# Final RMS norm and output store: gain multiply moved ahead of the statistics, with the row scaling split between the vector and scalar engines

A Trainium2 kernel in raw Bass, reviewed for correctness before it was run.

## The reference

~~~python
import math
import jax, jax.numpy as jnp
from jax import lax
import numpy as np
D_MODEL = 1024
BATCH = 1
SEQ = 256
DEPTH = 1
BLOCK = 128
A_GROUPS = 4
A_GROUP_DIM = 128
A_WIDTH = A_GROUPS * A_GROUP_DIM
B_HEADS = 4
B_QK_DIM = 64
B_V_DIM = 2 * B_QK_DIM
B_QK_WIDTH = B_HEADS * 2 * B_QK_DIM
B_WIDTH = B_HEADS * B_V_DIM
C_HEADS = 8
C_HEAD_DIM = 64
C_WIDTH = C_HEADS * C_HEAD_DIM
N_BRANCHES = 3
GATE_WIDTH = N_BRANCHES * D_MODEL
IN_SPLITS = (A_WIDTH, A_WIDTH, B_QK_WIDTH, B_QK_WIDTH, B_WIDTH, C_WIDTH, C_WIDTH, C_WIDTH, GATE_WIDTH)
IN_WIDTH = 2 * A_WIDTH + 2 * B_QK_WIDTH + B_WIDTH + 3 * C_WIDTH + GATE_WIDTH
N_EXPERTS = 16
N_GROUPS = 4
EXPERTS_PER_GROUP = N_EXPERTS // N_GROUPS
TOP_K = 2
D_FF_EXPERT = 512
EPS = 1e-6
kernel_name = "hybrid_gated_gmlp_diffattn_stickbreak_groupmoe"
def rms_norm(x, g):
    xf = x.astype(jnp.float32)
    y = xf * lax.rsqrt(jnp.mean(xf * xf, axis=-1, keepdims=True) + EPS)
    return (y * g.astype(jnp.float32)).astype(x.dtype)
def alibi_slopes(n):
    start = 2.0 ** (-8.0 / n)
    return jnp.asarray([start ** (i + 1) for i in range(n)], dtype=jnp.float32)
def chunked_spatial_gating(u, v, w_s, b_s, g_v):
    bsz, seq, _ = u.shape
    u = jax.nn.gelu(u)
    v = rms_norm(jax.nn.gelu(v), g_v)
    vc = v.reshape(bsz, seq // BLOCK, BLOCK, A_GROUPS, A_GROUP_DIM)
    causal = jnp.tril(jnp.ones((BLOCK, BLOCK), dtype=bool))
    w = jnp.where(causal[None], w_s, 0).astype(v.dtype)
    mixed = jnp.einsum('gts,bcsgd->bctgd', w, vc) + b_s.T.astype(v.dtype)[None, None, :, :, None]
    return u * mixed.reshape(bsz, seq, A_WIDTH)
def diff_attention(q, k, v, lam, slopes):
    bsz, seq = q.shape[:2]
    nb = seq // BLOCK
    scale = B_QK_DIM ** -0.5
    qb = jnp.moveaxis(q.reshape(bsz, nb, BLOCK, B_HEADS, 2, B_QK_DIM), 1, 0)
    key_pos = jnp.arange(seq)
    def one_block(args):
        qblk, i = args
        q_pos = i * BLOCK + jnp.arange(BLOCK)
        dist = (q_pos[:, None] - key_pos[None, :]).astype(jnp.float32)
        s = jnp.einsum('bqhmd,bkhmd->bhmqk', qblk, k).astype(jnp.float32) * scale
        s = s - slopes[None, :, None, None, None] * dist
        s = jnp.where(dist >= 0, s, -jnp.inf)
        p = jax.nn.softmax(s, axis=-1)
        a = p[:, :, 0] - lam * p[:, :, 1]
        return jnp.einsum('bhqk,bkhe->bqhe', a.astype(v.dtype), v)
    out = lax.map(one_block, (qb, jnp.arange(nb)))
    return jnp.moveaxis(out, 0, 1).reshape(bsz, seq, B_HEADS, B_V_DIM)
def stick_breaking_attention(q, k, v):
    bsz, seq = q.shape[:2]
    nb = seq // BLOCK
    scale = C_HEAD_DIM ** -0.5
    qb = jnp.moveaxis(q.reshape(bsz, nb, BLOCK, C_HEADS, C_HEAD_DIM), 1, 0)
    key_pos = jnp.arange(seq)
    def one_block(args):
        qblk, i = args
        q_pos = i * BLOCK + jnp.arange(BLOCK)
        strict = q_pos[:, None] > key_pos[None, :]
        z = jnp.einsum('bqhd,bkhd->bhqk', qblk, k).astype(jnp.float32) * scale
        log_beta = jax.nn.log_sigmoid(z)
        log_keep = jnp.where(strict, log_beta - z, 0.0)
        after = lax.cumsum(log_keep, axis=3, reverse=True) - log_keep
        a = jnp.where(strict, jnp.exp(log_beta + after), 0.0)
        return jnp.einsum('bhqk,bkhd->bqhd', a.astype(v.dtype), v)
    out = lax.map(one_block, (qb, jnp.arange(nb)))
    return jnp.moveaxis(out, 0, 1).reshape(bsz, seq, C_WIDTH)
def hybrid_mixer(xn, w_in, w_s, b_s, g_v, diff_lambda, subln_g, w_up_a, w_up_b, w_up_c, w_out, lambda_init):
    bsz, seq, _ = xn.shape
    proj = xn @ w_in
    points, acc = [], 0
    for width in IN_SPLITS[:-1]:
        acc += width
        points.append(acc)
    ua, va, qb, kb, vb, qc, kc, vc, gl = jnp.split(proj, points, axis=-1)
    y_a = chunked_spatial_gating(ua, va, w_s, b_s, g_v)
    lamp = diff_lambda.astype(jnp.float32)
    lam = jnp.exp(jnp.sum(lamp[0] * lamp[1])) - jnp.exp(jnp.sum(lamp[2] * lamp[3])) + lambda_init
    o_b = diff_attention(qb.reshape(bsz, seq, B_HEADS, 2, B_QK_DIM),
                         kb.reshape(bsz, seq, B_HEADS, 2, B_QK_DIM),
                         vb.reshape(bsz, seq, B_HEADS, B_V_DIM),
                         lam, alibi_slopes(B_HEADS))
    y_b = (rms_norm(o_b, subln_g) * (1.0 - lambda_init)).reshape(bsz, seq, B_WIDTH)
    y_c = stick_breaking_attention(qc.reshape(bsz, seq, C_HEADS, C_HEAD_DIM),
                                   kc.reshape(bsz, seq, C_HEADS, C_HEAD_DIM),
                                   vc.reshape(bsz, seq, C_HEADS, C_HEAD_DIM))
    g = jax.nn.sigmoid(gl.reshape(bsz, seq, N_BRANCHES, D_MODEL))
    merged = g[:, :, 0] * (y_a @ w_up_a) + g[:, :, 1] * (y_b @ w_up_b) + g[:, :, 2] * (y_c @ w_up_c)
    return merged @ w_out
def grouped_moe(xn, router_w, router_bias, w1, w3, w2):
    bsz, seq, d = xn.shape
    xt = xn.reshape(-1, d)
    aff = jax.nn.sigmoid((xt @ router_w).astype(jnp.float32))
    sel = aff + router_bias.astype(jnp.float32)
    grouped = sel.reshape(-1, N_GROUPS, EXPERTS_PER_GROUP)
    group_score = lax.top_k(grouped, TOP_K)[0].sum(-1)
    best = jnp.argmax(group_score, axis=-1)
    cand = jnp.take_along_axis(grouped, best[:, None, None], axis=1)[:, 0]
    _, local = lax.top_k(cand, TOP_K)
    idx = best[:, None] * EXPERTS_PER_GROUP + local
    w = jnp.take_along_axis(aff, idx, axis=1)
    w = w / jnp.sum(w, axis=-1, keepdims=True)
    gate = jnp.sum(jax.nn.one_hot(idx, N_EXPERTS, dtype=jnp.float32) * w[..., None], axis=1)
    h = jax.nn.silu(jnp.einsum('td,edf->tef', xt, w1)) * jnp.einsum('td,edf->tef', xt, w3)
    h = h * gate[:, :, None].astype(h.dtype)
    y = jnp.einsum('tef,efd->td', h, w2)
    return y.reshape(bsz, seq, d)
def setup_inputs(seed: int = 0) -> dict:
    key = jax.random.key(seed)
    ks = jax.random.split(key, 20)
    f32 = jnp.float32
    resid = (2 * DEPTH) ** -0.5
    nrm = lambda k, shape, s: jax.random.normal(k, shape, dtype=f32) * s
    return {
        "x": nrm(ks[0], (BATCH, SEQ, D_MODEL), 1.0),
        "norm_mix_gain": 1.0 + nrm(ks[1], (DEPTH, D_MODEL), 0.02),
        "w_in": nrm(ks[2], (DEPTH, D_MODEL, IN_WIDTH), D_MODEL ** -0.5),
        "gmlp_w_s": nrm(ks[3], (DEPTH, A_GROUPS, BLOCK, BLOCK), BLOCK ** -0.5),
        "gmlp_b_s": 1.0 + nrm(ks[4], (DEPTH, A_GROUPS, BLOCK), 0.02),
        "gmlp_v_gain": 1.0 + nrm(ks[5], (DEPTH, A_WIDTH), 0.02),
        "diff_lambda": nrm(ks[6], (DEPTH, 4, B_QK_DIM), 0.1),
        "diff_subln_gain": 1.0 + nrm(ks[7], (DEPTH, B_V_DIM), 0.02),
        "w_up_a": nrm(ks[8], (DEPTH, A_WIDTH, D_MODEL), A_WIDTH ** -0.5),
        "w_up_b": nrm(ks[9], (DEPTH, B_WIDTH, D_MODEL), B_WIDTH ** -0.5),
        "w_up_c": nrm(ks[10], (DEPTH, C_WIDTH, D_MODEL), C_WIDTH ** -0.5),
        "w_out": nrm(ks[11], (DEPTH, D_MODEL, D_MODEL), D_MODEL ** -0.5 * resid),
        "norm_ffn_gain": 1.0 + nrm(ks[12], (DEPTH, D_MODEL), 0.02),
        "router_w": nrm(ks[13], (D_MODEL, N_EXPERTS), D_MODEL ** -0.5),
        "router_bias": nrm(ks[14], (N_EXPERTS,), 0.01),
        "moe_w1": nrm(ks[15], (DEPTH, N_EXPERTS, D_MODEL, D_FF_EXPERT), D_MODEL ** -0.5),
        "moe_w3": nrm(ks[16], (DEPTH, N_EXPERTS, D_MODEL, D_FF_EXPERT), D_MODEL ** -0.5),
        "moe_w2": nrm(ks[17], (DEPTH, N_EXPERTS, D_FF_EXPERT, D_MODEL), D_FF_EXPERT ** -0.5 * resid),
        "final_gain": 1.0 + nrm(ks[18], (D_MODEL,), 0.02),
    }
def reference(x, norm_mix_gain, w_in, gmlp_w_s, gmlp_b_s, gmlp_v_gain, diff_lambda, diff_subln_gain,
              w_up_a, w_up_b, w_up_c, w_out, norm_ffn_gain, router_w, router_bias,
              moe_w1, moe_w3, moe_w2, final_gain):
    for l in range(DEPTH):
        lambda_init = 0.8 - 0.6 * math.exp(-0.3 * l)
        h = x + hybrid_mixer(rms_norm(x, norm_mix_gain[l]), w_in[l], gmlp_w_s[l], gmlp_b_s[l], gmlp_v_gain[l],
                             diff_lambda[l], diff_subln_gain[l], w_up_a[l], w_up_b[l], w_up_c[l], w_out[l],
                             lambda_init)
        x = h + grouped_moe(rms_norm(h, norm_ffn_gain[l]), router_w, router_bias,
                            moe_w1[l], moe_w3[l], moe_w2[l])
    return rms_norm(x, final_gain)
_drawn_inputs = setup_inputs
def setup_inputs(seed=0):
    import zlib
    import numpy as np
    out = dict(_drawn_inputs(seed))
    spreads = {}
    factors = {'norm_mix_gain': 2.781,
     'gmlp_b_s': 19.294,
     'gmlp_v_gain': 27.903,
     'final_gain': 24.51,
     'diff_lambda': 5.671,
     'diff_subln_gain': 64.0,
     'norm_ffn_gain': 8.0,
     'router_bias': 4.012}
    for name, (base, spread) in spreads.items():
        noise = np.random.default_rng([zlib.crc32(name.encode()), seed]).standard_normal(out[name].shape)
        drawn = base * np.exp(spread * noise) if base else spread * noise
        out[name] = __import__('jax').numpy.asarray(drawn.astype(out[name].dtype))
    for name, factor in factors.items():
        out[name] = (out[name] * factor).astype(out[name].dtype)
    return out
~~~

## The kernel before

This version passed the check below.

Parts that the change does not touch are left out, as marked.

~~~python
from contextlib import ExitStack
import concourse.bass as bass
import concourse.mybir as mybir
F32 = mybir.dt.float32
F32R = mybir.dt.float32r
I32 = mybir.dt.int32
ALU = mybir.AluOpType
ACT = mybir.ActivationFunctionType
AX = mybir.AxisListType
P = 128
EPS = 1e-6
LAMBDA_INIT = 0.8 - 0.6
MASKED = -1e30
def trunk(nc, x, norm_mix_gain, w_in, gmlp_w_s, gmlp_b_s, gmlp_v_gain, diff_lambda, diff_subln_gain,
          w_up_a, w_up_b, w_up_c, w_out, norm_ffn_gain, router_w, router_bias,
          moe_w1, moe_w3, moe_w2, final_gain, out):
    T, D = x.shape[1], x.shape[2]
    TT, KD = T // P, D // P
    NG = gmlp_w_s.shape[1]
    AW = NG * P
    BH, BQ = 4, 64
    CH, CD = 8, 64
    E = router_w.shape[1]
    EG = 4
    NGR = E // EG
    F = moe_w1.shape[3]
    KF = F // P
    PAIRS = E // 2
    J = 64
    STRIP = P // 4
    ROWS = 2 * P
    STRIPS = ((0, 0, 1, 1), (0, 0, 0, 1))
    FIRST, LEFT = 4, E - 4
    MAIN = 1 + LEFT // 4
    ROUNDS = 16
    W3 = 3 * P
    B_SCALE, C_SCALE = BQ ** -0.5, CD ** -0.5
    SLOPES = [(2.0 ** (-8.0 / BH)) ** (i + 1) for i in range(BH)]
    RING, MIX_RING, HI_RING = 8, 4, 4
    W1_SLOTS, W2_SLOTS, W3_SLOTS = ((7, 6), (2, 4)), (5, 1), ((0, 3), (8, 9))
    CW = 512
    UA, VA, QB, KB, VB, QC, KC, VC = range(8)
    PROJ = [QB, KB, VB, QC, KC, VC, VA, UA]
    BRANCHES = [("B", 10, w_up_b), ("C", 12, w_up_c), ("A", 8, w_up_a)]
    w_in_v = w_in[0].rearrange("(k p) n -> p k n", p=P)
    w_out_v = w_out[0].rearrange("(k p) n -> p k n", p=P)
    BY_ROWS = (VA, VB, VC)
# ... lines 48 to 52 left out
    NC = len(chunks)
    HALF = CW // 2
    NQ = 2 * len(PROJ)
    SETS = 2 * len(BRANCHES)
    OUT0 = NQ + 3 * SETS
    NU = OUT0 + 4
# ... lines 59 to 74 left out
    TIMELINE = [("proj", (0, 0)), ("proj", (0, 1)), ("proj", (1, 0)), ("proj", (1, 1)), ("ws_turn", 0),
# ... lines 76 to 101 left out
    with ExitStack() as ctx:
        def sb(name, shape, dt=F32):
            return ctx.enter_context(nc.sbuf_tensor(name, shape, dt))
        def sem(name):
            return ctx.enter_context(nc.semaphore(name))
        base = (nc.sbuf_base + 31) // 32 * 32
        ring_slab = sb("ring_slab", [P, RING * 4096 + 8192 + 4 * D + 2 * AW + 2 * 4096])
        SLOT = 4096 * 4
# ... lines 110 to 120 left out
        WORK = RING * SLOT
# ... lines 122 to 132 left out
        LATE = V + 8 * AW
# ... lines 134 to 195 left out
        YA, XA, XB, YB, ROUNDS_ROW = range(5)
# ... lines 197 to 199 left out
        bank = ctx.enter_context(nc.psum_tensor("bank", [P, 8, 512], F32))
        PJ, UP, SC, TR, OV = 0, 2, 4, 6, 7
# ... lines 202 to 205 left out
        ld_x = [sem(f"ld_x{a}") for a in range(TT)]
        ld_gain, ld_small, ld_ws, ld_final, first_half = (
            sem(n) for n in ("ld_gain", "ld_small", "ld_ws", "ld_final", "first_half"))
        consts_pool, consts_dve = sem("consts_pool"), sem("consts_dve")
        ident_ready, rw_scaled = sem("ident_ready"), sem("rw_scaled")
        pool_step = sem("pool_step")
        ws_masked = sem("ws_masked")
        bias_scaled, bias_masked = sem("bias_scaled"), sem("bias_masked")
        act_stat, dve_stat = sem("act_stat"), sem("dve_stat")
        head_mean, head_rs, head_diag = sem("head_mean"), sem("head_rs"), sem("head_diag")
        gain_turned, gain_ready = sem("gain_turned"), sem("gain_ready")
        turned = sem("turned")
        turn_taken_a, turn_taken_d = sem("turn_taken_a"), sem("turn_taken_d")
        ws_turned, wsT_ready = sem("ws_turned"), sem("wsT_ready")
        w_hi_first, w_hi_ready, w_lo_ready = sem("w_hi_first"), sem("w_hi_ready"), sem("w_lo_ready")
        y_hi_done = {name: sem("y_hi_done_" + name) for name in "BCA"}
        y_lo_done = {name: sem("y_lo_done_" + name) for name in "BCA"}
        proj_done = sem("proj_done")
        pj_taken = [sem("pj_taken0"), sem("pj_taken1")]
        b_scored, b_max, b_exp, b_comb, b_diff, b_turned, b_turn_taken = (
            sem(n) for n in ("b_scored", "b_max", "b_exp", "b_comb", "b_diff", "b_turned", "b_turn_taken"))
        b_ov, b_ov_a, b_ov_d, b_normed, b_nturned = (
            sem(n) for n in ("b_ov", "b_ov_a", "b_ov_d", "b_normed", "b_nturned"))
        c_scored, c_z, c_sp, c_summed, c_lo, c_prob, c_ov = (
            sem(n) for n in ("c_scored", "c_z", "c_sp", "c_summed", "c_lo", "c_prob", "c_ov"))
        c_abs = sem("c_abs")
        a_gelu, a_vn, a_mixed, a_biased, a_ready = (
            sem(n) for n in ("a_gelu", "a_vn", "a_mixed", "a_biased", "a_ready"))
        gate_ready, up_done, up_taken, merged = (sem(n) for n in ("gate_ready", "up_done", "up_taken", "merged"))
        merged_turned, merged_hi_ready, merged_lo_ready = (
            sem(n) for n in ("merged_turned", "merged_hi_ready", "merged_lo_ready"))
        out_done, h_ready, rows_ready = sem("out_done"), sem("h_ready"), sem("rows_ready")
        turned2, turn2_a, turn2_d = (sem(n) for n in ("turned2", "turn2_a", "turn2_d"))
        h_hi_done, h_lo_done = sem("h_hi_done"), sem("h_lo_done")
        nrs_ready, left_done, right_done = sem("nrs_ready"), sem("left_done"), sem("right_done")
        routed, aff_exp, masked, chosen_ready, pos_done, planned = (
            sem(n) for n in ("routed", "aff_exp", "masked", "chosen_ready", "pos_done", "planned"))
        stored = sem("stored")
        rs_diag_ready, rs_rows_done, rs_rows_ready = (sem(n) for n in ("rs_diag", "rs_rows", "rs_rows_ready"))
        sel_ready, gated_ready, counts_taken, filled, xg_a, xg_d = (
            sem(n) for n in ("sel", "gated", "counts_taken", "filled", "xg_a", "xg_d"))
        w1_half, w1_done, w3_half, w3_done, w2_half = (
            sem(n) for n in ("w1_half", "w1_done", "w3_half", "w3_done", "w2_half"))
        cols_done, cols_ready, selT_ready, silu_ready, he_ready, he_turned, heT_ready = (
            sem(n) for n in ("cols_done", "cols", "selT", "silu", "he", "he_turned", "heT"))
        slot_diag_ready, w_diag_ready, slot_rows_done, w_rows_done, slot_rows_ready, w_rows_ready = (
            sem(n) for n in ("slot_diag", "w_diag", "slot_rows_done", "w_rows_done", "slot_rows", "w_rows"))
        y_done, ye_a, ye_d = (sem(n) for n in ("y_done", "ye_a", "ye_d"))
        sel_step, rows_step = sem("sel_step"), sem("rows_step")
        def full_at(i):
            return slot_full[i % MIX_RING], 16 * (i // MIX_RING + 1)
        def unit_at(q):
            return (first_half, 16) if q == 0 else full_at(unit_chunk(q)[0])
        def unit_read(q):
            if q < NQ:
                return proj_done, q + 1
            if q < OUT0:
                s, r = (q - NQ) // 3, (q - NQ) % 3
                return (up_done, 2 * s + 2) if r == 2 else (proj_done, NQ + 2 * s + r + 1)
            return out_done, TT * (q - OUT0 + 1)
        def hi_at(q):
            return (w_hi_first, 1) if q == 0 else (w_hi_ready, q)
        def part_of(tensor, q):
            c, how, h = unit_chunk(q)
            chunk = tensor[:, c % MIX_RING, :].rearrange("p (k n) -> p k n", k=4 if how == "up" else KD)
            if how == "rows":
                return chunk[:, h * 4:(h + 1) * 4, :]
            n = chunk.shape[2] // 2
            return chunk[:, :, h * n:(h + 1) * n]
        def raw(q):
            return part_of(ring, q)
        def lo(q):
            return part_of(ring_lo, q)
        def hi(q):
            return w_hi[q % HI_RING][:, :].rearrange("p (k n) -> p k n", k=raw(q).shape[1])
        SS, MS, RS, NRS = 0, 8, 16, 20
        LAMP, LAME, NLAM = 24, 26, 28
        NMAX, SUM, COEF = 32, 40, 48
        SSB, MSB, RSB = 56, 64, 72
        SSV, MSV, RSV = 80, 82, 84
        COLS, SLOTS, SLOT0, GATES = 100, 104, 108, 110
        MIX_GAIN, LAST_SS = 116, 124
        def col(c, n=1):
            return st[:, c:c + n]
        def set_banks(s):
            return (PJ, UP) if s % 2 == 0 else (SC, TR)
        def out_bank(n):
            return UP if n == 0 else SC
        def turn_bank(a):
            return TR if a == 0 else PJ
        mix_scratch = diffT[:, :, :].rearrange("p m n -> p (m n)")[:, 0:AW]
        sub_gain_scaled = st[:, 90:91]
        def proj_dst(c, half):
            dst = {UA: uT, VA: va, QB: qbT, KB: kbT, VB: vb, QC: qcT, KC: kcT, VC: vc}[PROJ[c]]
            return dst[:, half, :] if PROJ[c] in BY_ROWS else dst[:, 2 * half:2 * half + 2, :]
        def bank_view(c, half):
            b = bank[:, PJ + half, :]
            return b if PROJ[c] in BY_ROWS else b.rearrange("p (h t) -> p h t", t=T)
        def slot_at(j):
            return ring[:, j, :] if j < RING else late_slots[j - RING][:, :]
        def last_round(eng):
            eng.wait_ge(planned, 1)
            return eng.value_load(plan[0:1, ROUNDS_ROW, 1:2], min_val=MAIN - 1, max_val=ROUNDS - 2)
        def fills(m, y, i):
            return 4 * m + 2 * y + i + 5
        def block_order(tensor, n, a):
            q = CW // KD
            return tensor[:, a, :].rearrange("p (k q) -> p q k", k=KD)[:, n * q:(n + 1) * q, :]
        def row_order(n, a):
            return h_sb[:, a, n * CW:(n + 1) * CW].rearrange("p (q k) -> p q k", k=KD)
        def z_banks(y):
            return (7, 6) if y else (6, 7)
        block = ctx.enter_context(nc.Block())
        @block.sync
        def _(sp):
# ... lines 321 to 344 left out
            for i in range(NC):
# ... lines 346 to 361 left out
                if i == 0:
                    sp.dma_start(dst[:, :, 0:HALF], chunks[i][:, :, 0:HALF]).then_inc(first_half, 16)
                    sp.dma_start(dst[:, :, HALF:CW], chunks[i][:, :, HALF:CW]).then_inc(slot_full[0], 16)
                else:
                    sp.dma_start(dst, chunks[i]).then_inc(slot_full[i % MIX_RING], 16)
# ... lines 367 to 407 left out
            pass_w1(2, 1, next_y)
            for b, read in enumerate((w3_half, w3_done)):
                sp.wait_ge(read, 2)
                side_w3(b, 1, 0, next_y)
            pass_w2(2, next_x)
            for b in range(2):
                side_w3(b, 1, 1, next_y)
            last = sp.value_load(plan[0:1, ROUNDS_ROW, 1:2], min_val=MAIN - 1, max_val=ROUNDS - 2)
            with sp.Fori(1, last) as m:
                next_x = experts((XA, XB), m + 1)
                pass_w1(2 * m + 1, 0, next_x)
                this_y, next_y = experts((YA, YB), m), experts((YA, YB), m + 1)
                pass_w2(2 * m + 1, this_y)
                for b in range(2):
                    load_pair(b, W3_SLOTS[0], moe_w3, next_x, w3_in[0])
                pass_w1(2 * m + 2, 1, next_y)
                pass_w2(2 * m + 2, next_x)
                for b in range(2):
                    load_pair(b, W3_SLOTS[1], moe_w3, next_y, w3_in[1])
            this_y = experts((YA, YB), last)
            sp.wait_ge(w1_done, 2 * last + 1)
            sp.dma_start(gain, final_gain.partition_broadcast(P)).then_inc(ld_final, 16)
            pass_w2(2 * last + 1, this_y)
            for a in range(TT):
                for b in range(2):
                    half = slice(b * CW, (b + 1) * CW)
                    sp.wait_ge(rows_ready, 2 * a + b + 1)
                    sp.dma_start(out[0, a * P:(a + 1) * P, half], xn[:, a, half]).then_inc(stored, 16)
            sp.wait_ge(stored, 16 * 2 * TT)
        @block.gpsimd
        def _(pool):
            pool.memset(ident[:, :], 0.0).then_inc(pool_step, 1)
            pool.wait_ge(pool_step, 1)
            pool.affine_select(out=ident[:, :], in_=ident[:, :], compare_op=ALU.not_equal, fill=1.0, base=0,
                               pattern=[[-1, P]], channel_multiplier=1).then_inc(ident_ready, 1)
            pool.memset(ones[:, :], 1.0).then_inc(pool_step, 1)
            pool.memset(c_mask[:, :], 0.0).then_inc(pool_step, 1)
            pool.iota(dist_i[:, 0:P], pattern=[[-1, P]], base=0, channel_multiplier=1).then_inc(pool_step, 1)
            pool.iota(dist_i[:, P:W3], pattern=[[-1, 2 * P]], base=P, channel_multiplier=1).then_inc(pool_step, 1)
            pool.iota(iota_i[:, :], pattern=[[1, T + J]], base=0, channel_multiplier=0).then_inc(pool_step, 1)
            pool.wait_ge(pool_step, 6)
            pool.affine_select(out=from_here[:, :], in_=ones[:, :], compare_op=ALU.is_ge, fill=0.0, base=0,
                               pattern=[[-1, P]], channel_multiplier=1).then_inc(consts_pool, 1)
            pool.affine_select(out=before[:, :], in_=ones[:, :], compare_op=ALU.is_gt, fill=0.0, base=0,
                               pattern=[[1, P]], channel_multiplier=-1).then_inc(consts_pool, 1)
            for c in (0, 2):
                pool.affine_select(out=c_mask[:, c * P:(c + 1) * P], in_=c_mask[:, c * P:(c + 1) * P],
                                   compare_op=ALU.is_gt, fill=MASKED, base=0, pattern=[[1, P]],
                                   channel_multiplier=-1).then_inc(consts_pool, 1)
            pool.wait_ge(bias_scaled, BH)
            pool.affine_select(out=b_bias[:, :, 0:P], in_=b_bias[:, :, 0:P], compare_op=ALU.is_ge, fill=MASKED,
# ... lines 459 to 470 left out
        def _(act):
            def square_sum(src, dst, width):
                act.activation(scratch_of(width), src, ACT.Square, accum_out=dst).then_inc(act_stat, 1)
            def scratch_of(width):
                return scratch[:, 0:width]
            def sqrt(dst, src, need):
                act.wait_ge(dve_stat, need)
                act.activation(dst, src, ACT.Sqrt).then_inc(act_stat, 1)
            act.preload_act_table_set("sqrt_and_others")
            act.wait_ge(ld_x[0], 16)
            square_sum(h_sb[:, 0, :], col(SS), D)
            act.wait_ge(head_mean, 2)
            act.activation(col(RS), col(MS), ACT.Sqrt).then_inc(head_rs, 1)
            act.wait_ge(ld_x[1], 16)
            act.wait_ge(act_stat, 1)
            square_sum(h_sb[:, 1, :], col(SS + 1), D)
            sqrt(col(RS + 1), col(MS + 1), 2)
            act.wait_ge(gain_ready, 1)
            for k in range(KD):
                act.wait_ge(turned, k // 2 * 2 + 2)
                act.activation(x_hi[:, k, :], bank[:, SC + k // 2, k % 2 * T:(k % 2 + 1) * T], ACT.Copy,
                               scale=col(MIX_GAIN + k)).then_inc(turn_taken_a, 1)
            def split_hi(q):
                if q >= NU:
                    return
                act.wait_ge(*unit_at(q))
                if q >= HI_RING:
                    act.wait_ge(*unit_read(q - HI_RING))
                act.activation(hi(q), raw(q), ACT.Copy).then_inc(w_hi_ready, 1)
            for q in (1, 2):
                split_hi(q)
# ... lines 502 to 504 left out
            def proj(c, half):
# ... lines 506 to 509 left out
                act.wait_ge(proj_done, 2 * c + 1)
                act.activation(proj_dst(c, 0), bank_view(c, 0), ACT.Copy).then_inc(pj_taken[0], 1)
            def b_scores(h):
                q = h % 2
                act.wait_ge(b_max, h + 1)
                for m in range(2):
                    for blk, (lo, hi) in enumerate(((0, P), (P, W3))):
                        act.activation(prob[:, 2 * q + m, lo:hi], prob[:, 2 * q + m, lo:hi], ACT.Exp,
                                       bias=col(NMAX + 4 * q + 2 * blk + m),
                                       accum_out=col(SUM + 4 * q + 2 * blk + m)).then_inc(b_exp, 1)
                if h == 0:
                    act.wait_ge(dve_stat, 4)
                    act.activation(col(LAME, 2), col(LAMP, 2), ACT.Exp).then_inc(act_stat, 1)
            def b_turn(h):
                act.wait_ge(b_turned, h + 1)
                if h >= 2:
                    act.wait_ge(b_ov, h - 1)
                act.activation(diffT[:, h % 2, :], bank[:, TR, 0:W3], ACT.Copy).then_inc(b_turn_taken, 1)
            def b_values(h):
                act.wait_ge(b_ov_d, h + 1)
                for a in range(TT):
                    if h or a:
                        act.wait_ge(b_ov_a, TT * h + a)
                    act.activation(gate[:, 0, 0:P], o_b[:, a, h, :], ACT.Square,
                                   accum_out=col(SSB + BH * a + h)).then_inc(b_ov_a, 1)
            def b_norm(_):
                act.preload_act_table_set("sqrt_and_others")
                sqrt(col(RSB, TT * BH), col(MSB, TT * BH), 6)
                act.preload_act_table_set("natural_log_exp_and_others")
            def b_done(_):
                act.wait_ge(consts_dve, 5)
                for i, b in enumerate((TR, PJ)):
                    act.wait_ge(b_nturned, i + 1)
                    act.activation(y_hi["B"][:, 2 * i:2 * i + 2, :], bank[:, b, :].rearrange("p (h t) -> p h t", t=T),
                                   ACT.Copy, scale=sub_gain_scaled).then_inc(y_hi_done["B"], 1)
            def c_keep(h):
                act.wait_ge(c_z, h + 1)
# ... lines 547 to 550 left out
                act.wait_ge(c_abs, 3 * h + 1)
                act.activation(w, w, ACT.Exp, scale=-1.0).then_inc(c_abs, 1)
                act.wait_ge(c_abs, 3 * h + 2)
                act.activation(w, w, ACT.Ln, bias=1.0).then_inc(c_abs, 1)
# ... lines 555 to 557 left out
            def c_values(h):
                if h % 2:
# ... lines 560 to 563 left out
                    act.activation(y_hi["C"][:, t, :], bank[:, OV, (t % 2) * T:(t % 2 + 1) * T],
                                   ACT.Copy).then_inc(y_hi_done["C"], 1)
            def a_gelu_(_):
                for half in range(2):
# ... lines 568 to 573 left out
                for a in range(TT):
                    if a:
                        act.wait_ge(act_stat, 6)
                    act.activation(mix_scratch, va[:, a, :], ACT.Square,
                                   accum_out=col(SSV + a)).then_inc(act_stat, 1)
                act.preload_act_table_set("sqrt_and_others")
            def a_norm(_):
# ... lines 581 to 592 left out
            def ups(s):
                split_hi(set_unit(s, 2) + 3)
                if s == 2:
                    act.wait_ge(a_ready, TT)
                    act.activation(y_hi["A"][:, :, :], uT[:, :, :], ACT.Copy).then_inc(y_hi_done["A"], 1)
            def high_rows(n, a):
                act.wait_ge(h_ready, TT * n + a + 1)
                act.activation(block_order(h_hi, n, a), row_order(n, a), ACT.Copy).then_inc(h_hi_done, 1)
            def outs(j):
                split_hi(OUT0 + j + 3)
# ... lines 603 to 611 left out
            STEPS = {"proj": lambda i: proj(*i), "splits": splits, "b_scores": b_scores, "b_turn": b_turn,
# ... lines 613 to 618 left out
            def turned_rows(a):
                act.wait_ge(turned2, 2 * a + 1)
                act.activation(hT[:, 0:4, a * P:(a + 1) * P], bank[:, turn_bank(a), :].rearrange("p (k t) -> p k t", t=P),
                               ACT.Copy).then_inc(turn2_a, 1)
            act.preload_act_table_set("sqrt_and_others")
            for a in range(TT):
                act.wait_ge(h_ready, 3 + a)
                act.wait_ge(act_stat, 8 + a)
                act.activation(junk, h_sb[:, a, :], ACT.Square, accum_out=col(SS + a)).then_inc(act_stat, 1)
                if a == 0:
                    high_rows(1, 0)
# ... lines 630 to 635 left out
            for a in range(TT):
                act.activation(rt[:, 0, a * E:(a + 1) * E], bank[:, SC, a * E:(a + 1) * E], ACT.Exp,
                               scale=col(NRS + a)).then_inc(aff_exp, 1)
            act.wait_ge(rs_rows_done, 1)
            act.activation(col_rows[:, 1, :].rearrange("p (c t) -> p c t", c=2),
                           bank[:, 6, 0:T].unsqueeze(1).to_broadcast([P, 2, T]), ACT.Copy).then_inc(rs_rows_ready, 1)
            act.preload_act_table_set("silu_and_others")
            def gathered_rows(b, k, count):
# ... lines 644 to 648 left out
            def high_y(count, b, z):
                act.wait_ge(y_done, count)
                act.activation(ye_hi[:, b, :], bank[:, z, :], ACT.Copy).then_inc(ye_a, 1)
            def expert_pass(m, y, first=False, end=False):
                n = 2 * m + y
# ... lines 654 to 656 left out
                else:
                    act.wait_ge(cols_done, 1)
                    act.activation(col(COLS, 4), bank[:, 4, 0:4], ACT.Copy).then_inc(cols_ready, 2)
                act.wait_ge(w1_done, n + 1)
                act.wait_ge(cols_ready, n + 1)
                act.activation(silu, bank[:, z1, :], ACT.Silu, scale=col(COLS + 2 * y + 1)).then_inc(silu_ready, 1)
                if y and not end:
                    act.wait_ge(w3_half, 2 * m + 2)
                    gathered_rows(5, 2, fills(m, 0, 1))
                elif first:
                    act.wait_ge(slot_rows_done, 1)
                    act.activation(slot_rows, bank[:, 4, :], ACT.Copy).then_inc(slot_rows_ready, 1)
                act.wait_ge(he_turned, n + 1)
                act.activation(heT[:, :, :], bank[:, z1, :].rearrange("p (f j) -> p f j", j=P),
                               ACT.Copy).then_inc(heT_ready, 1)
                if y and not end:
                    gathered_rows(5, 6, fills(m, 1, 1))
                high_y(4 * m + 2 * y + 1, 0, z3)
            act.wait_ge(ld_small, 16 * 8)
            for i, b in enumerate((6, 7, 4, 5)):
                gathered_rows(b, 2 * i, i + 1)
            for y in range(2):
                expert_pass(0, y, True)
            last = last_round(act)
            with act.Fori(1, last) as m:
                for y in range(2):
                    expert_pass(m, y)
            for y in range(2):
                expert_pass(last, y, end=True)
            high_y(4 * last + 4, 1, z_banks(1)[0])
            act.preload_act_table_set("sqrt_and_others")
            for b, sums_done in enumerate((left_done, right_done)):
                act.wait_ge(sums_done, 1)
                for a in range(TT):
                    if b or a:
                        act.wait_ge(act_stat, 11 + TT * b + a)
                    act.activation(gate[:, 0, :], bank[:, 2 * b + a, :], ACT.Square,
                                   accum_out=col(LAST_SS + TT * b + a)).then_inc(act_stat, 1)
            for a in range(TT):
                sqrt(col(RS + a), col(MS + a), 13 + 3 * a)
        @block.vector
        def _(dve):
            n_stat = [0]
            def stat(ins):
                n_stat[0] += 1
                ins.then_inc(dve_stat, 1)
                dve.wait_ge(dve_stat, n_stat[0])
            def mean_inverse(dst, src, width):
                stat(dve.tensor_scalar(dst, src, 1.0 / width, EPS, ALU.mult, ALU.add))
                stat(dve.reciprocal(dst, dst))
            def split_lo(q):
                if q >= NU:
                    return
                dve.wait_ge(*hi_at(q))
                dve.tensor_tensor(lo(q), raw(q), hi(q).bitcast(F32), ALU.subtract).then_inc(w_lo_ready, 1)
            dve.wait_ge(pool_step, 6)
            dve.tensor_copy(dist, dist_i).then_inc(consts_dve, 1)
            dve.tensor_copy(iota[:, :], iota_i[:, :]).then_inc(consts_dve, 1)
            dve.wait_ge(consts_dve, 2)
            for h in range(BH):
                dve.tensor_scalar(b_bias[:, h, :], dist, -SLOPES[h], None, ALU.mult).then_inc(bias_scaled, 1)
            dve.wait_ge(act_stat, 1)
            dve.tensor_scalar(col(MS), col(SS), 1.0 / D, EPS, ALU.mult, ALU.add).then_inc(head_mean, 1)
            dve.wait_ge(head_mean, 1)
            dve.reciprocal(col(MS), col(MS)).then_inc(head_mean, 1)
            dve.wait_ge(ident_ready, 1)
            dve.wait_ge(head_rs, 1)
            dve.tensor_scalar(rs_diags[:, 0, :], ident[:, :], col(RS), None, ALU.mult).then_inc(head_diag, 1)
            dve.wait_ge(gain_turned, 1)
            dve.tensor_copy(col(MIX_GAIN, KD), bank[:, UP, 0:KD]).then_inc(gain_ready, 1)
            dve.wait_ge(act_stat, 2)
            mean_inverse(col(MS + 1), col(SS + 1), D)
            dve.wait_ge(act_stat, 3)
            dve.tensor_scalar(rs_diags[:, 1, :], ident[:, :], col(RS + 1), None, ALU.mult).then_inc(head_diag, 1)
            dve.wait_ge(*unit_at(0))
            dve.tensor_copy(hi(0), raw(0)).then_inc(w_hi_first, 1)
# ... lines 733 to 792 left out
            def b_combine(h):
                q = h % 2
                if h == 0:
# ... lines 796 to 799 left out
                    stat(dve.tensor_reduce(col(LAMP, 2), gated_up[:, 0, 0:2 * BQ].rearrange("p (a q) -> p a q", q=BQ),
                                           AX.X, ALU.add))
                    dve.wait_ge(act_stat, 4)
                    dve.scalar_tensor_tensor(out=col(NLAM), in0=col(LAME + 1), scalar=-LAMBDA_INIT, in1=col(LAME),
                                             op0=ALU.add, op1=ALU.subtract).then_inc(consts_dve, 1)
# ... lines 805 to 810 left out
                lam_cols = st[:, COEF + 4 * q + 1:COEF + 4 * q + 4:2]
                dve.tensor_scalar(lam_cols, lam_cols, col(NLAM), None, ALU.mult).then_inc(b_comb, 1)
                dve.wait_ge(b_comb, 7 * h + 6)
                if h >= 2:
# ... lines 815 to 829 left out
            def b_norm(_):
                dve.wait_ge(b_ov_a, TT * BH)
                mean_inverse(col(MSB, TT * BH), col(SSB, TT * BH), P)
                dve.wait_ge(act_stat, 5)
                dve.wait_ge(b_ov_d, BH)
                o8 = o_b[:, :, :, :].rearrange("p a h n -> p (a h) n")
# ... lines 836 to 867 left out
            def a_norm(_):
                dve.wait_ge(act_stat, 7)
                mean_inverse(col(MSV, TT), col(SSV, TT), AW)
                dve.wait_ge(act_stat, 8)
                for a in range(TT):
                    dve.scalar_tensor_tensor(out=va[:, a, :], in0=va[:, a, :], scalar=col(RSV + a),
# ... lines 874 to 918 left out
            def outs(j):
                split_lo(OUT0 + j + 2)
                n, h = out_part(j)
                if h:
                    for a in range(TT):
                        dve.wait_ge(out_done, 2 * j + a + 1)
                        cols = slice(n * CW, (n + 1) * CW)
                        dve.tensor_tensor(h_sb[:, a, cols], h_sb[:, a, cols], bank[:, out_bank(n) + a, :],
                                          ALU.add).then_inc(h_ready, 1)
                if (n, h) == (0, 1):
                    for a in range(TT):
                        low_rows(0, a)
            STEPS = {"proj": lambda i: proj(*i), "splits": splits, "va_out": va_out, "ws_turn": ws_turn,
# ... lines 932 to 942 left out
            turned_rows(0)
            dve.wait_ge(act_stat, 10)
            mean_inverse(col(MS, TT), col(SS, TT), D)
            turned_rows(1)
            dve.wait_ge(act_stat, 11)
            dve.tensor_scalar(col(NRS, TT), col(RS, TT), -1.0, None, ALU.mult).then_inc(nrs_ready, 1)
            dve.tensor_tensor(rs_diag, ident[:, :].unsqueeze(1).to_broadcast([P, TT, P]),
                              col(RS, TT).unsqueeze(2).to_broadcast([P, TT, P]), ALU.mult).then_inc(rs_diag_ready, 1)
            for a in range(TT):
                low_rows(1, a)
# ... lines 953 to 969 left out
            NGT = TT * NGR
# ... lines 971 to 1098 left out
            def next_rows(m):
                dve.wait_ge(filled, 4 * m + 4)
                dve.tensor_scalar(col(SLOTS, 4), col(SLOTS, 4), float(-ROWS), None, ALU.add).then_inc(sel_step, 1)
                dve.wait_ge(sel_step, 3 * m + 1)
                for a in range(TT):
# ... lines 1104 to 1110 left out
            def pass_rows(steps, y, columns):
                dve.wait_ge(rows_step, steps)
                dve.tensor_scalar(same, slot_rows, col(SLOT0), None, ALU.is_equal).then_inc(rows_step, 1)
                dve.wait_ge(rows_step, steps + 1)
                dve.tensor_tensor(selT[:, y, :], same[:, 0:T], same[:, T:2 * T], ALU.add).then_inc(selT_ready, 1)
# ... lines 1116 to 1153 left out
                        gathered_rows(4, fills(m, 1, 0))
                    pass_rows(6 * m + 6, 0, True)
                    low_y(4 * m + 3, 0, z3)
                elif first:
                    dve.wait_ge(w_rows_done, 1)
                    dve.tensor_copy(col_rows[:, 0, :], bank[:, 5, :]).then_inc(w_rows_ready, 1)
                    next_rows(0)
                    dve.wait_ge(slot_rows_ready, 1)
                    dve.wait_ge(rs_rows_ready, 1)
                    pass_rows(0, 0, False)
                    low_y(1, 0, z3)
                    pass_rows(3, 1, False)
                else:
                    pass_rows(6 * m + 3, 1, True)
                    low_y(4 * m + 1, 0, z3)
            for y in range(2):
                expert_pass(0, y, True)
            last = last_round(dve)
            with dve.Fori(1, last) as m:
                for y in range(2):
                    expert_pass(m, y)
            for y in range(2):
                expert_pass(last, y, end=True)
            low_y(4 * last + 4, 1, z_banks(1)[0])
            for a in range(TT):
                dve.wait_ge(act_stat, 14 + a)
                stat(dve.tensor_tensor(col(MS + a), col(LAST_SS + a), col(LAST_SS + TT + a), ALU.add))
                mean_inverse(col(MS + a), col(MS + a), D)
            dve.wait_ge(ld_final, 16)
            for a in range(TT):
                dve.wait_ge(act_stat, 16 + a)
                for b in range(2):
                    half = slice(b * CW, (b + 1) * CW)
                    dve.scalar_tensor_tensor(out=xn[:, a, half], in0=bank[:, 2 * b + a, :], scalar=col(RS + a),
                                             in1=gain[:, half], op0=ALU.mult, op1=ALU.mult).then_inc(rows_ready, 1)
        @block.tensor
        def _(pe):
            pe.wait_ge(pool_step, 2)
            pe.wait_ge(ident_ready, 1)
            for i in range(5):
                pe.matmul(bank[:, UP + 1, 0:T], ident[:, :], ones[:, :].unsqueeze(1).to_broadcast([P, 2, P]),
                          start=True, stop=True)
            pe.wait_ge(ld_gain, 16)
            pe.transpose(bank[:, UP, 0:KD], gain_rows, ident[0:KD, 0:KD]).then_inc(gain_turned, 1)
            for a in range(TT):
                pe.wait_ge(head_diag, a + 1)
                for k in range(KD):
                    ins = pe.matmul(bank[:, SC + k // 2, (k % 2) * T + a * P:(k % 2) * T + (a + 1) * P],
                                    h_sb[:, a, k * P:(k + 1) * P], rs_diags[:, a, :], start=True, stop=True)
                    if a:
                        ins.then_inc(turned, 1)
            def ws_turn(_):
                pe.wait_ge(ws_masked, 1)
                pe.wait_ge(turn_taken_d, KD)
                for g in range(NG):
                    ins = pe.transpose(bank[:, TR, g * P:(g + 1) * P], ws[:, g, :], ident[:, :])
                ins.then_inc(ws_turned, 1)
            def standing_w(dst, q):
                parts = ((hi(q), x_hi), (hi(q), x_lo), (lo(q), x_hi))
                for part, (w, xp) in enumerate(parts):
                    if part == 2:
                        pe.wait_ge(w_lo_ready, q + 1)
# ... lines 1216 to 1222 left out
                return ins
            def standing_rows(b, q, s_hi, s_lo, k0, first, last, done=None):
                for a in range(TT):
                    rows = slice(a * P, (a + 1) * P)
# ... lines 1227 to 1389 left out
            STEPS = {"proj": lambda i: proj(*i), "ws_turn": ws_turn, "b_scores": b_scores, "b_turn": b_turn,
# ... lines 1391 to 1396 left out
            def turn_rows(a):
                pe.wait_ge(h_ready, 3 + a)
                for b in range(2):
                    for i in range(4):
# ... lines 1401 to 1447 left out
            def matrices(slots, k):
                return [slot_at(j).rearrange("p (k n) -> p k n", k=k) for j in slots]
            def scatter(count, y, b, done=None):
                for ready, part in ((ye_a, ye_hi), (ye_d, ye_lo)):
                    pe.wait_ge(ready, count)
# ... lines 1453 to 1548 left out
_INS = ["x", "norm_mix_gain", "w_in", "gmlp_w_s", "gmlp_b_s", "gmlp_v_gain", "diff_lambda", "diff_subln_gain",
        "w_up_a", "w_up_b", "w_up_c", "w_out", "norm_ffn_gain", "router_w", "router_bias",
        "moe_w1", "moe_w3", "moe_w2", "final_gain"]
def kernel(**inputs):
# ... lines 1553 to 1557 left out
    for name in _INS:
        a = np.ascontiguousarray(inputs[name])
        arrays["in_" + name] = a
        args.append(nc.dram_tensor("in_" + name, a.shape, mybir.dt.from_np(a.dtype), kind="ExternalInput").ap())
    args.append(nc.dram_tensor("out_0", inputs["x"].shape, F32, kind="ExternalOutput").ap())
# ... lines 1563 to 1566 left out
~~~

## The change

The tail should no longer do all of a tile's output work after its square root. While the scalar engine sums squares of the four accumulator banks, the vector engine multiplies the other banks by `final_gain` into `xn`. Once the inverse RMS columns exist, the vector engine scales rows of tile 0 and the scalar engine scales rows of tile 1, each in place, with one `rows_ready` semaphore per tile. The sqrt table load also moves ahead of the last `high_y` copy, so that it overlaps waiting.

~~~diff
--- before.py
+++ after.py
@@ -233,9 +233,10 @@
             sem(n) for n in ("a_gelu", "a_vn", "a_mixed", "a_biased", "a_ready"))
         gate_ready, up_done, up_taken, merged = (sem(n) for n in ("gate_ready", "up_done", "up_taken", "merged"))
         merged_turned, merged_hi_ready, merged_lo_ready = (
             sem(n) for n in ("merged_turned", "merged_hi_ready", "merged_lo_ready"))
-        out_done, h_ready, rows_ready = sem("out_done"), sem("h_ready"), sem("rows_ready")
+        out_done, h_ready, weighed_banks = sem("out_done"), sem("h_ready"), sem("weighed_banks")
+        rows_ready = [sem(f"rows_ready{a}") for a in range(TT)]
         turned2, turn2_a, turn2_d = (sem(n) for n in ("turned2", "turn2_a", "turn2_d"))
         h_hi_done, h_lo_done = sem("h_hi_done"), sem("h_lo_done")
         nrs_ready, left_done, right_done = sem("nrs_ready"), sem("left_done"), sem("right_done")
         routed, aff_exp, masked, chosen_ready, pos_done, planned = (
@@ -284,8 +285,9 @@
         SSB, MSB, RSB = 56, 64, 72
         SSV, MSV, RSV = 80, 82, 84
         COLS, SLOTS, SLOT0, GATES = 100, 104, 108, 110
         MIX_GAIN, LAST_SS = 116, 124
+        LAST_BANKS = ((0, 0), (0, 1), (1, 0), (1, 1))
         def col(c, n=1):
             return st[:, c:c + n]
         def set_banks(s):
             return (PJ, UP) if s % 2 == 0 else (SC, TR)
@@ -430,9 +432,9 @@
             pass_w2(2 * last + 1, this_y)
             for a in range(TT):
                 for b in range(2):
                     half = slice(b * CW, (b + 1) * CW)
-                    sp.wait_ge(rows_ready, 2 * a + b + 1)
+                    sp.wait_ge(rows_ready[a], b + 1)
                     sp.dma_start(out[0, a * P:(a + 1) * P, half], xn[:, a, half]).then_inc(stored, 16)
             sp.wait_ge(stored, 16 * 2 * TT)
         @block.gpsimd
         def _(pool):
@@ -682,19 +684,25 @@
                 for y in range(2):
                     expert_pass(m, y)
             for y in range(2):
                 expert_pass(last, y, end=True)
+            act.preload_act_table_set("sqrt_and_others")
             high_y(4 * last + 4, 1, z_banks(1)[0])
-            act.preload_act_table_set("sqrt_and_others")
-            for b, sums_done in enumerate((left_done, right_done)):
-                act.wait_ge(sums_done, 1)
-                for a in range(TT):
-                    if b or a:
-                        act.wait_ge(act_stat, 11 + TT * b + a)
-                    act.activation(gate[:, 0, :], bank[:, 2 * b + a, :], ACT.Square,
-                                   accum_out=col(LAST_SS + TT * b + a)).then_inc(act_stat, 1)
+            for i, (b, a) in enumerate(LAST_BANKS):
+                act.wait_ge(left_done if b == 0 else right_done, 1)
+                if i:
+                    act.wait_ge(act_stat, 11 + i)
+                if i % 2:
+                    act.wait_ge(weighed_banks, i)
+                act.activation(gate[:, 0, :], bank[:, 2 * b + a, :], ACT.Square,
+                               accum_out=col(LAST_SS + TT * b + a)).then_inc(act_stat, 1)
             for a in range(TT):
                 sqrt(col(RS + a), col(MS + a), 13 + 3 * a)
+            act.wait_ge(act_stat, 17)
+            act.wait_ge(weighed_banks, 4)
+            for b in range(2):
+                half = slice(b * CW, (b + 1) * CW)
+                act.activation(xn[:, 1, half], xn[:, 1, half], ACT.Copy, scale=col(RS + 1)).then_inc(rows_ready[1], 1)
         @block.vector
         def _(dve):
             n_stat = [0]
             def stat(ins):
@@ -1174,19 +1182,25 @@
                     expert_pass(m, y)
             for y in range(2):
                 expert_pass(last, y, end=True)
             low_y(4 * last + 4, 1, z_banks(1)[0])
+            dve.wait_ge(ld_final, 16)
+            for i, (b, a) in enumerate((LAST_BANKS[j] for j in (1, 0, 3, 2))):
+                dve.wait_ge(left_done if b == 0 else right_done, 1)
+                if i % 2:
+                    dve.wait_ge(act_stat, 11 + i)
+                half = slice(b * CW, (b + 1) * CW)
+                dve.tensor_tensor(xn[:, a, half], bank[:, 2 * b + a, :], gain[:, half], ALU.mult)\
+                   .then_inc(weighed_banks, 1)
             for a in range(TT):
                 dve.wait_ge(act_stat, 14 + a)
                 stat(dve.tensor_tensor(col(MS + a), col(LAST_SS + a), col(LAST_SS + TT + a), ALU.add))
                 mean_inverse(col(MS + a), col(MS + a), D)
-            dve.wait_ge(ld_final, 16)
-            for a in range(TT):
-                dve.wait_ge(act_stat, 16 + a)
-                for b in range(2):
-                    half = slice(b * CW, (b + 1) * CW)
-                    dve.scalar_tensor_tensor(out=xn[:, a, half], in0=bank[:, 2 * b + a, :], scalar=col(RS + a),
-                                             in1=gain[:, half], op0=ALU.mult, op1=ALU.mult).then_inc(rows_ready, 1)
+            dve.wait_ge(act_stat, 16)
+            dve.wait_ge(weighed_banks, 4)
+            for b in range(2):
+                half = slice(b * CW, (b + 1) * CW)
+                dve.tensor_scalar(xn[:, 0, half], xn[:, 0, half], col(RS), None, ALU.mult).then_inc(rows_ready[0], 1)
         @block.tensor
         def _(pe):
             pe.wait_ge(pool_step, 2)
             pe.wait_ge(ident_ready, 1)
~~~

## The check

The check is the build for the chip, then a run in the instruction-level simulator with its race detector on. The run must end, and the outputs must be finite and agree with the reference within bounds. The ways it can end:

A. it passes
B. a data race: two accesses to the same memory (SBUF, PSUM or DRAM) that nothing orders, a PSUM bank conflict among them
C. a semaphore race: a wait that different increments can meet, or an increment or clear that is not ordered with a wait and can change what the wait sees
D. deadlock or hang: instructions wait on each other for ever, whether the build finds the cycle, the simulator stops, or the run times out
E. NaN or inf turns up in an output or on the way
F. wrong values: finite, but they differ from the reference by more than the check allows
G. a read of memory that was never written or still holds another tile's data, or an access out of bounds
H. the build refuses the kernel: no space, an operand or instruction that the hardware rules do not allow, or a check of the builder such as low-precision accumulation
I. the chip stops the program with an error

## The review, before the run

Here TT = 2. The banks are 0 = (b0,a0), 1 = (b0,a1), 2 = (b1,a0) and 3 = (b1,a1).

**PSUM banks, ACT against DVE.** The Trainium skill's PSUM page says that two engines on one bank and quadrant collide even when both only read, so every pair must be ordered. ACT squares banks 0, 1, 2, 3; DVE multiplies 1, 0, 3, 2.
- `act_stat` is 11 on entry: the old second square waited for 12, and the old DVE waits of 16 and 17 agree. The squares therefore complete at 12, 13, 14 and 15.
- Bank 0: DVE's i=1 waits for `act_stat` 12, which is square 0.
- Bank 1: ACT's i=1 waits for `weighed_banks` 1, which is DVE's first multiply.
- Bank 2: DVE's i=3 waits for `act_stat` 14, which is the third square.
- Bank 3: ACT's i=3 waits for `weighed_banks` 3, which is DVE's third multiply.
- All other overlaps are on different banks.

**PE against DVE.** DVE now reads banks 0 and 1 directly after `left_done`, while PE may still add to banks 2 and 3. The old ACT code read both left banks on that same single wait, so one increment covers both. Banks 2 and 3 wait for `right_done`.

**Deadlock.** The chain is DVE multiply 1, ACT square 1, then DVE multiply 3 and ACT square 3. DVE's multiply 0 needs only square 0. Nothing waits backwards.
- The earlier `dve.wait_ge(ld_final, 16)` follows the last `low_y`, so PE already has everything it needs from DVE.
- SP issues the gain load after `w1_done`, ahead of any wait on `rows_ready`.

**Statistics.** The multiplies do not go through `stat`, so `dve_stat` still reaches 13 and 16 for the two square roots. DVE's waits of 14 and 15 still cover `LAST_SS` columns 0 and 2, then 1 and 3. The square roots bring `act_stat` to 16 and 17.

**In-place scaling.** DVE waits for `act_stat` 16 and its own `weighed_banks` 4 before it touches `xn[:, 0, half]`. ACT waits for `act_stat` 17 (its own `col(RS + 1)`) and `weighed_banks` 4 before `xn[:, 1, half]`. Same-engine and cross-engine read-after-write are both covered.

**Semaphores.** `weighed_banks` has one incrementing engine, DVE. `rows_ready` is split, so DVE alone raises entry 0 and ACT alone raises entry 1. SP waits for 1 and 2 on each. `stored` still ends at 64. Two more semaphores leave the listed total below the 256 on the core, of which some are reserved.

**Table set.** The sqrt preload now precedes the last `high_y`, which is only an `ACT.Copy`. The ScalarE page lists copy as filler in every set, and this kernel already runs Copy under that set. The last Silu is earlier on the same engine.

**Operands and numerics.** `tensor_tensor` takes one PSUM input and one SBUF input. `tensor_scalar` with a column and `Copy` with a column scale both appear elsewhere in the file. Computing (x·gain)·rs in place of (x·rs)·gain changes only rounding.

**Least trusted place: the storage behind `xn`.** Its placement is not shown, and the slab is heavily shared. Before, `xn` was written only after all four squares and both scatters. Now `xn[:, 1, 0:512]` can be written after `left_done`, while PE still reads `ye_hi`, `ye_lo` and `selT` for the right half and ACT writes its discarded squares into `gate[:, 0, :]`.

Weights and `heT` are no longer live, because the last `low_y` waits, through ACT's last `high_y`, on the final `y_done` count. `gain` is loaded once the first w1 slots are free, which suggests that tail buffers sit in dead ring slots; `xn` there would be safe. Only an overlap with `ye`, `selT` or `gate` would break it, and nothing visible points to one.

Chances: A 84%, B 8%, C 1%, D 2%, E 1%, F 2%, G 1%, H 1%, I 0%.

Forecast: A.

## The result

The version passed the check. It also gave the right result on a Trainium2 chip.

## An earlier try

An earlier version of this change failed with a data race:

~~~text
PsumBankConflict: PSUM bank conflict (core 0): DVE READ(bank) and the earlier Activation READ(bank) both use PSUM bank 0, partitions 0-31, and nothing orders them: the earlier instruction is Activation instruction #213 and engine DVE is only synchronized with Activation instructions through #212. Two engines may not access one 2048-byte PSUM bank within the same 32-partition quadrant at the same time, reads included and whether or not their bytes overlap (here partitions 0-127 on Activation and 0-127 on DVE): the bank is one single-ported RAM per partition and the hardware does not arbitrate. On trn2 the NEFF runs to completion and NRT reports TRAINIUM_NC_ERROR_TYPE_PSUM_COLLISION (NRT_EXEC_COMPLETED_WITH_ERR, code 1004), a colliding read can return corrupted data and a colliding Activation or DVE write is mostly dropped; measured for every pairing of a PE write, an Activation read or write and a DVE read or write in one block, clean across quadrants and across banks. Order the two with a semaphore wait, or put them on different banks. (neuron-cc's scheduler fences such pairs, in a pass concourse does not run; Tile serializes the accesses to each PSUM bank.)
[cut]
~~~

From that version to this one:

~~~diff
--- before.py
+++ after.py
@@ -280,19 +280,19 @@
         def hi(q):
             return w_hi[q % HI_RING][:, :].rearrange("p (k n) -> p k n", k=raw(q).shape[1])
         SS, MS, RS, NRS = 0, 8, 16, 20
         LAMP, LAME, NLAM = 24, 26, 28
         NMAX, SUM, COEF = 32, 40, 48
         SSB, MSB, RSB = 56, 64, 72
         SSV, MSV, RSV = 80, 82, 84
         COLS, SLOTS, SLOT0, GATES = 100, 104, 108, 110
         MIX_GAIN, LAST_SS = 116, 124
-        LAST_BANKS = ((0, 0), (0, 1), (1, 1), (1, 0))
+        LAST_BANKS = ((0, 0), (0, 1), (1, 0), (1, 1))
         def col(c, n=1):
             return st[:, c:c + n]
         def set_banks(s):
             return (PJ, UP) if s % 2 == 0 else (SC, TR)
         def out_bank(n):
             return UP if n == 0 else SC
         def turn_bank(a):
             return TR if a == 0 else PJ
         mix_scratch = diffT[:, :, :].rearrange("p m n -> p (m n)")[:, 0:AW]
@@ -684,26 +684,26 @@
                 for y in range(2):
                     expert_pass(m, y)
             for y in range(2):
                 expert_pass(last, y, end=True)
             act.preload_act_table_set("sqrt_and_others")
             high_y(4 * last + 4, 1, z_banks(1)[0])
             for i, (b, a) in enumerate(LAST_BANKS):
                 act.wait_ge(left_done if b == 0 else right_done, 1)
                 if i:
-                    act.wait_ge(act_stat, 10 + i)
+                    act.wait_ge(act_stat, 11 + i)
                 if i % 2:
                     act.wait_ge(weighed_banks, i)
                 act.activation(gate[:, 0, :], bank[:, 2 * b + a, :], ACT.Square,
                                accum_out=col(LAST_SS + TT * b + a)).then_inc(act_stat, 1)
             for a in range(TT):
                 sqrt(col(RS + a), col(MS + a), 13 + 3 * a)
-            act.wait_ge(act_stat, 16)
+            act.wait_ge(act_stat, 17)
             act.wait_ge(weighed_banks, 4)
             for b in range(2):
                 half = slice(b * CW, (b + 1) * CW)
                 act.activation(xn[:, 1, half], xn[:, 1, half], ACT.Copy, scale=col(RS + 1)).then_inc(rows_ready[1], 1)
         @block.vector
         def _(dve):
             n_stat = [0]
             def stat(ins):
                 n_stat[0] += 1
@@ -1181,27 +1181,27 @@
                 for y in range(2):
                     expert_pass(m, y)
             for y in range(2):
                 expert_pass(last, y, end=True)
             low_y(4 * last + 4, 1, z_banks(1)[0])
             dve.wait_ge(ld_final, 16)
             for i, (b, a) in enumerate((LAST_BANKS[j] for j in (1, 0, 3, 2))):
                 dve.wait_ge(left_done if b == 0 else right_done, 1)
                 if i % 2:
-                    dve.wait_ge(act_stat, 10 + i)
+                    dve.wait_ge(act_stat, 11 + i)
                 half = slice(b * CW, (b + 1) * CW)
                 dve.tensor_tensor(xn[:, a, half], bank[:, 2 * b + a, :], gain[:, half], ALU.mult)\
                    .then_inc(weighed_banks, 1)
             for a in range(TT):
-                dve.wait_ge(act_stat, 13 + a)
+                dve.wait_ge(act_stat, 14 + a)
                 stat(dve.tensor_tensor(col(MS + a), col(LAST_SS + a), col(LAST_SS + TT + a), ALU.add))
                 mean_inverse(col(MS + a), col(MS + a), D)
-            dve.wait_ge(act_stat, 15)
+            dve.wait_ge(act_stat, 16)
             dve.wait_ge(weighed_banks, 4)
             for b in range(2):
                 half = slice(b * CW, (b + 1) * CW)
                 dve.tensor_scalar(xn[:, 0, half], xn[:, 0, half], col(RS), None, ALU.mult).then_inc(rows_ready[0], 1)
         @block.tensor
         def _(pe):
             pe.wait_ge(pool_step, 2)
             pe.wait_ge(ident_ready, 1)
             for i in range(5):
~~~

## Which parts matter

Each of these was run through the same check:

- the change without its part at lines 686 to 697 (from `high_y(4 * last + 4, 1, z_banks(1)[0])`) of the kernel before: failed with a data race ("PsumBankConflict: PSUM bank conflict (core 0): Activation READ(bank) and the earlier DVE READ(bank) both use PSUM bank 1, partitions 0-31, and nothing orders them: the earlier instruction is DVE instruction #386 and engine Activation is only synchronized with DVE instructions through #384. Two engines may not access one 2048-byte PSUM bank within the same 32-partition quadrant at the same time, reads included and whether or not their bytes overlap (here partitions 0-127 on DVE and 0-127 on Activation): the bank is one single-ported RAM per partition and ")

## Why

The change holds because every shared bank has an explicit wait between its two readers, and because the counts are right for this program. Here TT is 2.

**Base of `act_stat`.** In the kernel before, the second square waited with `act.wait_ge(act_stat, 11 + TT * b + a)`, which is 12. The count is therefore 11 on entry, the four squares complete at 12, 13, 14 and 15, and the two square roots bring it to 16 and 17. All the new waits on `act_stat` use that base.

**Banks the DVE reads second.** ACT takes banks 0, 1, 2, 3 and the DVE takes 1, 0, 3, 2.
- The DVE's second multiply reads bank 0 behind `dve.wait_ge(act_stat, 11 + i)`, which is 12, the first square.
- Its fourth reads bank 2 behind 14, the third square.

The earlier try wrote `10 + i`. Its first such wait was for 11, a count already reached, so it held nothing back. The tool reported bank 0, with the DVE "only synchronized with Activation instructions through #212" while the square was #213. The wait itself was one increment short. Two engines that only read were still refused.

**Banks ACT reads second.** ACT squares bank 1 behind `act.wait_ge(weighed_banks, i)` with i = 1, the DVE's first multiply. It squares bank 3 behind 3, the third multiply. With the ACT part put back to its old form, that wait was gone, and the run failed on bank 1 with the DVE as the earlier reader. The two failures cover the two directions of the handshake.

**Bank order and statistics.** `dve.wait_ge(act_stat, 14 + a)` for a = 0 covers three squares. It then reads `LAST_SS` columns 0 and 2, written by the squares of banks 0 and 2. That works because banks 0 and 2 are among the first three squares. The earlier try put `(1, 1)` third and `(1, 0)` fourth. Even with its base corrected, the sum for tile 0 would have been ordered after bank 3 and not bank 2. This follows from the code and was not run alone. The final version changed order and counts together.

**No cycle.** The DVE's first multiply waits for no square. ACT's first square waits for no multiply. Counting from 0, square 1 waits for multiply 0, multiply 1 for square 0, square 3 for multiply 2 and multiply 3 for square 2. Each names an earlier place in the other engine's order, so both engines advance.

**In-place scaling and stores.** The DVE waits for `act_stat` 16 and `weighed_banks` 4 before scaling `xn[:, 0, half]`. ACT waits for 17 and 4 before `xn[:, 1, half]`. `sp.wait_ge(rows_ready[a], b + 1)` counts increments from one engine only. One shared semaphore would have let ACT's increment satisfy the wait for a DVE row. That was not run.

**Numbers.** The product becomes (x · gain) · rs in place of (x · rs) · gain, which changes only rounding.

**Not settled.** The placement of `xn` and the PE lines that raise `left_done` and `right_done` are among the lines left out. The clean run shows no race there, but not by what margin. The run without the ACT part stopped at the bank conflict, so it does not show what the missing tile-1 scaling would have done. No run isolates the moved table preload, and no timing is given.

## On a chip

The Trainium skill's ScalarE page gives `Sqrt` a loose error budget and says a function missing from the active set yields wrong values without a fault. Here the chip run gave the right result, which closes that for the inputs run. The bank ordering rests on the code's waits, and the conflict message says that on trn2 such a fault ends with code 1004.

## The review in hindsight

The forecast was right. The deciding step was fixing the base from the old code: "`act_stat` is 11 on entry: the old second square waited for 12". It was followed by pairing each bank with its wait, bank by bank. That is exactly the number the earlier try had wrong, and the bank-1 wait the review named was in the part whose removal failed on bank 1.

The review placed its least trust in the storage behind `xn`, and no run showed trouble there. Its remark that DVE's waits "still cover `LAST_SS` columns 0 and 2, then 1 and 3" is correct, but it does not say that this depends on bank 2 being among the first three squares. The earlier try had that order wrong too. It would have been the more useful place to dwell on.

## What to carry to other kernels

When two engines that used to read the same PSUM banks one after the other are made to overlap, list every bank with its first and second reader and find the wait between them, for read against read as well. Derive the entry value of a running semaphore from its increments or from existing waits that agree with each other, because a base one too low leaves every wait one increment short and can turn the first into a no-op. When the order of the producing instructions is rearranged, check again which results each count covers.
